# Start of the first layer: half of the opening modulation moved from Vector-engine dot products to TensorE row products, with new input layouts and a reordered load sequence

A Trainium2 kernel in Tile, reviewed for correctness before it was run.

## The reference

~~~python
import jax, jax.numpy as jnp
from jax import lax
import numpy as np
D_MODEL = 1024
BATCH = 1
SEQ = 512
DEPTH = 2
ATTN_WIDTH = D_MODEL // 2
HEAD_DIM = 64
N_ATTN_HEADS = ATTN_WIDTH // HEAD_DIM
CONV_WIDTH = D_MODEL - ATTN_WIDTH
CONV_K = 3
DILATED_BRANCHES = ((128, 1), (512, 4), (2048, 16))
BLOCK = 128
D_FF = 2816
N_SUB = 3
N_MOD = 3
IN_COLS = 3 * ATTN_WIDTH + 3 * CONV_WIDTH
EPS = 1e-6
NEG = -1e30
kernel_name = "hymba_dilated_attn_shortconv_macaron"
def _rmsnorm(x, g):
    xf = x.astype(jnp.float32)
    y = xf * lax.rsqrt(jnp.mean(xf * xf, axis=-1, keepdims=True) + EPS)
    return (y * g.astype(jnp.float32)).astype(x.dtype)
def _band_attention(q, k, v, span):
    n, L, h, hd = q.shape
    nb = L // BLOCK
    qb = q.reshape(n, nb, BLOCK, h, hd)
    kb = k.reshape(n, nb, BLOCK, h, hd)
    vb = v.reshape(n, nb, BLOCK, h, hd)
    zk = jnp.zeros_like(kb[:, :1])
    k2 = jnp.concatenate([jnp.concatenate([zk, kb[:, :-1]], axis=1), kb], axis=2)
    v2 = jnp.concatenate([jnp.concatenate([zk, vb[:, :-1]], axis=1), vb], axis=2)
    s = jnp.einsum('nbqhd,nbkhd->nbhqk', qb, k2).astype(jnp.float32) * (hd ** -0.5)
    qi = jnp.arange(BLOCK)[:, None] + BLOCK
    kj = jnp.arange(2 * BLOCK)[None, :]
    dist = qi - kj
    band = (dist >= 0) & (dist <= span)
    blk = jnp.arange(nb)[:, None, None]
    mask = band[None] & ((blk > 0) | (kj[None] >= BLOCK))
    s = jnp.where(mask[None, :, None], s, NEG)
    m = jnp.max(s, axis=-1, keepdims=True)
    p = jnp.exp(s - m)
    l = jnp.sum(p, axis=-1, keepdims=True)
    o = jnp.einsum('nbhqk,nbkhd->nbqhd', (p / l).astype(v.dtype), v2)
    lse = (m + jnp.log(l))[..., 0]
    return o.reshape(n, L, h, hd), lse.transpose(0, 1, 3, 2).reshape(n, L, h)
def _dilated_branch(q, k, v, window, dilation):
    b, s, h, hd = q.shape
    L = s // dilation
    Lp = -(-L // BLOCK) * BLOCK
    def to_res(t):
        t = t.reshape(b, L, dilation, h, hd).transpose(0, 2, 1, 3, 4).reshape(b * dilation, L, h, hd)
        return jnp.pad(t, ((0, 0), (0, Lp - L), (0, 0), (0, 0)))
    o, lse = _band_attention(to_res(q), to_res(k), to_res(v), window // dilation)
    o = o[:, :L].reshape(b, dilation, L, h, hd).transpose(0, 2, 1, 3, 4).reshape(b, s, h, hd)
    lse = lse[:, :L].reshape(b, dilation, L, h).transpose(0, 2, 1, 3).reshape(b, s, h)
    return o, lse
def _dilated_attention(q, k, v):
    outs, lses = [], []
    for window, dilation in DILATED_BRANCHES:
        o, lse = _dilated_branch(q, k, v, window, dilation)
        outs.append(o)
        lses.append(lse)
    wts = jax.nn.softmax(jnp.stack(lses, axis=-1), axis=-1)
    return jnp.einsum('bshr,rbshd->bshd', wts.astype(q.dtype), jnp.stack(outs, axis=0))
def _short_conv(u, w, bias):
    y = lax.conv_general_dilated(
        u, w[:, None, :].astype(u.dtype), window_strides=(1,),
        padding=((CONV_K - 1, 0),), dimension_numbers=('NWC', 'WIO', 'NWC'),
        feature_group_count=u.shape[-1])
    return y + bias
def _swiglu(h, w1, w2):
    g, up = jnp.split(h @ w1, 2, axis=-1)
    return (jax.nn.silu(g) * up) @ w2
def _mixer(h, w_in, q_g, k_g, conv_w, conv_b, w_out):
    b, s, _ = h.shape
    A, C = ATTN_WIDTH, CONV_WIDTH
    proj = h @ w_in
    q, k, v, gb, gc, u = jnp.split(proj, [A, 2 * A, 3 * A, 3 * A + C, 3 * A + 2 * C], axis=-1)
    q = _rmsnorm(q.reshape(b, s, N_ATTN_HEADS, HEAD_DIM), q_g)
    k = _rmsnorm(k.reshape(b, s, N_ATTN_HEADS, HEAD_DIM), k_g)
    v = v.reshape(b, s, N_ATTN_HEADS, HEAD_DIM)
    y_attn = _dilated_attention(q, k, v).reshape(b, s, A)
    y_conv = gb * _short_conv(gc * u, conv_w, conv_b)
    return jnp.concatenate([y_attn, y_conv], axis=-1) @ w_out
def setup_inputs(seed: int = 0) -> dict:
    key = jax.random.key(seed)
    ks = jax.random.split(key, 14)
    D = D_MODEL
    nrm = jax.random.normal
    return {
        "x": nrm(ks[0], (BATCH, SEQ, D), jnp.float32),
        "c": nrm(ks[1], (BATCH, D), jnp.float32),
        "w_ada": nrm(ks[2], (DEPTH, D, N_SUB * N_MOD * D), jnp.float32) * (0.5 * D ** -0.5),
        "b_ada": nrm(ks[3], (DEPTH, N_SUB * N_MOD * D), jnp.float32) * 0.02,
        "norm_g": 1.0 + 0.02 * nrm(ks[4], (DEPTH, N_SUB, D), jnp.float32),
        "w_in": nrm(ks[5], (DEPTH, D, IN_COLS), jnp.float32) * D ** -0.5,
        "q_norm_g": 1.0 + 0.02 * nrm(ks[6], (DEPTH, HEAD_DIM), jnp.float32),
        "k_norm_g": 1.0 + 0.02 * nrm(ks[7], (DEPTH, HEAD_DIM), jnp.float32),
        "conv_w": nrm(ks[8], (DEPTH, CONV_K, CONV_WIDTH), jnp.float32) * CONV_K ** -0.5,
        "conv_b": nrm(ks[9], (DEPTH, CONV_WIDTH), jnp.float32) * 0.02,
        "w_out": nrm(ks[10], (DEPTH, D, D), jnp.float32) * D ** -0.5,
        "ffn_w1": nrm(ks[11], (DEPTH, 2, D, 2 * D_FF), jnp.float32) * D ** -0.5,
        "ffn_w2": nrm(ks[12], (DEPTH, 2, D_FF, D), jnp.float32) * D_FF ** -0.5,
    }
def reference(x, c, w_ada, b_ada, norm_g, w_in, q_norm_g, k_norm_g, conv_w, conv_b,
              w_out, ffn_w1, ffn_w2):
    b = x.shape[0]
    for layer in range(DEPTH):
        mod = (jax.nn.silu(c) @ w_ada[layer] + b_ada[layer]).reshape(b, N_SUB, N_MOD, D_MODEL)
        shift = mod[:, :, 0, None, :]
        scale = mod[:, :, 1, None, :]
        gate = mod[:, :, 2, None, :]
        def ada(z, i):
            return _rmsnorm(z, norm_g[layer, i]) * (1.0 + scale[:, i]) + shift[:, i]
        x = x + 0.5 * gate[:, 0] * _swiglu(ada(x, 0), ffn_w1[layer, 0], ffn_w2[layer, 0])
        x = x + gate[:, 1] * _mixer(ada(x, 1), w_in[layer], q_norm_g[layer], k_norm_g[layer],
                                    conv_w[layer], conv_b[layer], w_out[layer])
        x = x + 0.5 * gate[:, 2] * _swiglu(ada(x, 2), ffn_w1[layer, 1], ffn_w2[layer, 1])
    return x
_drawn_inputs = setup_inputs
def setup_inputs(seed=0):
    import zlib
    import numpy as np
    out = dict(_drawn_inputs(seed))
    spreads = {}
    factors = {'norm_g': 3.993, 'q_norm_g': 34.151, 'k_norm_g': 34.321, 'conv_b': 29.23}
    for name, (base, spread) in spreads.items():
        noise = np.random.default_rng([zlib.crc32(name.encode()), seed]).standard_normal(out[name].shape)
        drawn = base * np.exp(spread * noise) if base else spread * noise
        out[name] = __import__('jax').numpy.asarray(drawn.astype(out[name].dtype))
    for name, factor in factors.items():
        out[name] = (out[name] * factor).astype(out[name].dtype)
    return out
~~~

## The kernel before

This version passed the check below.

Parts that the change does not touch are left out, as marked.

~~~python
import math
from contextlib import ExitStack, nullcontext
import numpy as np
import concourse.bass as bass
import concourse.tile as tile
from concourse import mybir
from concourse._compat import with_exitstack
F32 = mybir.dt.float32
F32R = mybir.dt.float32r
BF16 = mybir.dt.bfloat16
I32 = mybir.dt.int32
AF = mybir.ActivationFunctionType
ALU = mybir.AluOpType
AX = mybir.AxisListType
D = 1024
S = 512
DEPTH = 2
KD = D // 128
HEADS = 8
HD = 64
DFF = 2816
NF = DFF // 128
EPS = 1e-6
NEG = -1e30
NP = NF // 2
PARTS = ((0, 4), (4, 4), (8, 3))
MIXER = (("heads", 0), ("heads", 1), ("conv", 0), ("heads", 2), ("heads", 3), ("conv", 1), ("conv", 2), ("conv", 3))
SUMMED = 1536
ROOTED = 2560
DRAINED = 3328
PACE = 768
LATER = 2048
EARLY = 128
AHEAD = 2
LOADED = 2
SUMS = 2
MOVING = {2: 0, 1: 1, 3: 2, 5: 3, 7: 4, 6: 5, 4: 6, 11: 1, 12: 0, 13: 1, 14: 0, 21: 6, 22: 2, 23: 6, 24: 2}
SPLIT = 3
HALVES = (slice(0, 256), slice(256, 512))
# ... lines 40 to 76 left out
def trunk(ctx: ExitStack, tc: tile.TileContext, t: dict):
    nc = tc.nc
    PSUM = bass.MemoryType.PSUM
    base = ctx.enter_context(tc.tile_pool(name="base", bufs=1))
    wp = ctx.enter_context(tc.tile_pool(name="wp", bufs=1))
    tmp = ctx.enter_context(tc.tile_pool(name="tmp", bufs=1))
    psum = ctx.enter_context(tc.tile_pool(name="psum", bufs=1, space=PSUM))
    def acc_bank():
        return psum.tile([128, 512], F32, name="acc", tag="acc", bufs=6)
    def tp_bank(dt=F32):
        return psum.tile([128, 512], dt, name="tp", tag="tp", bufs=2)
    s_bank = acc_bank
    def half_kb(name):
        return tmp.tile([128, S], F32, name=name, tag="ev", bufs=8)
    def sums():
        return tmp.tile([128, S], F32, name="ssq", tag="ssq", bufs=1)
    cb = base.tile([128, D], F32, name="cb")
    x = [base.tile([128, S], F32, name=f"x{j}") for j in range(KD)]
    par = base.tile([128, t["par"].shape[1]], F32, name="par")
# ... lines 96 to 99 left out
    ident = base.tile([128, 128], F32, name="ident")
    mask = base.tile([128, 512], F32, name="mask")
    identr = base.tile([128, 128], F32R, name="identr")
    ones = base.tile([128, 1], F32, name="ones")
    nc.vector.memset(ones, 1.0)
    row = base.tile([1, 128], F32, name="row")
    nc.vector.memset(row, 1.0)
    qkg = base.tile([128, DEPTH, 4, HD], F32, name="qkg")
# ... lines 108 to 113 left out
    def raw_tile():
        return wp.tile([128, 1024], F32, name="raw", tag="raw", bufs=5)
# ... lines 116 to 119 left out
    def halves(key, raw, n=1024):
        pool, bufs = place.get(key, (wp, 4))
        hi = pool.tile([128, 1024], F32R, name="whi", tag="whi", bufs=bufs)[:, :n]
        lo = pool.tile([128, 1024], F32R, name="wlo", tag="wlo", bufs=bufs)[:, :n]
        nc.scalar.activation(hi, raw, AF.Copy)
        nc.vector.tensor_tensor(out=lo, in0=raw, in1=hi.bitcast(F32), op=ALU.subtract)
        return hi, lo
# ... lines 127 to 132 left out
    def load_unit(key, src, n):
# ... lines 134 to 140 left out
        if which == 1:
            b[11] = sum_pool[0].tile([128, 1024], F32, name="left", tag="left", bufs=3)
            nc.sync.dma_start(b[11], b11)
            return b[11]
        if which == 5:
            b["sum"] = sum_pool[0].tile([128, 1024], F32, name="sum", tag="sum", bufs=2)
            nc.sync.dma_start(b["sum"], b21)
            add_block(b["sum"], b22)
            return b["sum"]
        if which == 2:
            b[12] = load(b12)
            return b[12]
        return load(b22) if which == 4 else None
    def split_unit(key, raw, src, n):
        if key[0] != "w1" or key[4] > 10:
# ... lines 156 to 165 left out
        if which == 1:
            nc.scalar.activation(raw, raw, AF.Copy, scale=-1.0)
        elif which == 5:
            nc.vector.tensor_tensor(out=raw, in0=raw, in1=b[11], op=ALU.add)
# ... lines 170 to 174 left out
    lead = [AHEAD, LOADED, SUMS]
    hold = [len(order)]
    def fetch(upto):
        for i in range(min(upto + lead[1] + lead[2], len(order))):
            key, src, n = order[i]
            if i not in loaded and (i < upto + lead[1] or key[0] == "w1" and key[4] == 5):
                loaded[i] = load_unit(key, src, n)
        for i in range(len(fetched), min(upto, hold[0])):
            key, src, n = order[i]
            fetched.append(split_unit(key, loaded[i], src, n))
            loaded[i] = None
    used = [0]
    def weights(*key):
        i = used[0]
        used[0] += 1
        assert order[i][0] == key, (order[i][0], key)
        fetch(i + 1 + lead[0])
        return fetched[i]
    steps = []
    def after(columns, step):
        steps.append([columns, step])
    def tick(columns):
        if steps:
            steps[0][0] -= columns
            while steps and steps[0][0] <= 0:
                over, step = steps.pop(0)
                step()
# ... lines 202 to 209 left out
    def product(out, a, b, first, last):
        nc.tensor.matmul(out, a[0], b[0], start=first, stop=False)
        nc.tensor.matmul(out, a[0], b[1], start=False, stop=False)
        nc.tensor.matmul(out, a[1], b[0], start=False, stop=last)
    def shared_bulk(out, a, b, first):
        for i, (p, q) in enumerate(((a[0], b[0]), (a[0], b[1]), (a[1], b[0]))):
            nc.tensor.matmul(out, p, q, start=first and i == 0, stop=i == 2, skip_group_check=True)
        tick(out.shape[-1])
    mods = {}
    def mod_tile(l, s):
        raw = base.tile([128, 3, KD], F32, name=f"mod{l}{s}")
        fin = base.tile([128, 3, KD], F32, name=f"fin{l}{s}")
        mods[l, s] = raw, fin
        return raw, fin
    def ada_load(l, s, m, j):
        w = wp.tile([128, D], F32, name="ada", tag="ada", bufs=2)
        nc.sync.dma_start(w, t["w_ada"][l, (s * 3 + m) * KD + j])
        return w
    def ada_job(w, l, s, m, j):
        raw, _ = mods[l, s]
        nc.vector.scalar_tensor_tensor(w, w, 1.0, cb, op0=ALU.mult, op1=ALU.mult,
                                       accum_out=raw[:, m, j:j + 1])
    def ada_norm(l, s, j):
        raw, fin = mods[l, s]
        nc.vector.tensor_tensor(out=fin[:, 0:2, j], in0=raw[:, 0:2, j], in1=b_ada[:, l, s, 0:2, j], op=ALU.add)
        nc.vector.scalar_tensor_tensor(fin[:, 1, j], fin[:, 1, j], 1.0, norm_g[:, l, s, j],
                                       op0=ALU.add, op1=ALU.mult)
    def ada_gate(l, s):
        raw, fin = mods[l, s]
        nc.vector.tensor_tensor(out=fin[:, 2], in0=raw[:, 2], in1=b_ada[:, l, s, 2], op=ALU.add)
        if s != 1:
# ... lines 241 to 244 left out
    def next_job(n=1):
        for _ in range(n):
            if jobs:
                fetch_job(2)
                f, args = jobs.pop(0)
                w = ready.pop(0)
                with tc.issue_after(ended[0].ins) if ended else nullcontext():
                    f(*w, *args)
    def fetch_job(n):
        for f, args in jobs[len(ready):n]:
            ready.append([ada_load(*args)] if f is ada_job else [])
    def later(l, s):
        def gate(l, s):
            for j in range(KD):
                jobs.append((ada_job, (l, s, 2, j)))
            jobs.append((ada_gate, (l, s)))
        def norm(l, s):
            mod_tile(l, s)
            for j in range(KD):
                for m in range(2):
                    jobs.append((ada_job, (l, s, m, j)))
            jobs.append((ada_norm, (l, s, slice(0, KD))))
        if s == 0:
            gate(l, 0 if l == 0 else 1)
            if l == 0:
                norm(l, 1)
# ... lines 271 to 279 left out
    def rsqrt(ss, n, inv):
        def small(dt=F32):
            return tmp.tile([128, 8], dt, name="sm", tag="sm", bufs=24)[:, :n]
# ... lines 283 to 299 left out
        return joined(product(line(e, 0.375, -1.25), e), 1.875, y, ALU.add)
    def squares(acc, j, cols):
        if j == 0:
            nc.scalar.activation(acc[:, cols], x[j][:, cols], AF.Square)
            return
        sq = half_kb("sq")[:, :cols.stop - cols.start]
        nc.scalar.activation(sq, x[j][:, cols], AF.Square)
        nc.vector.tensor_tensor(out=acc[:, cols], in0=acc[:, cols], in1=sq, op=ALU.add)
    def inv_rms(acc, n):
        ss = tp_bank()
        for i in range(n):
            nc.tensor.matmul(ss[:, i:i + 1], acc[:, i * 128:(i + 1) * 128], ones, start=(i == 0), stop=(i == n - 1),
                             skip_group_check=True)
        return rsqrt(ss[:, 0:n], n, 1.0 / D)
    def spread(r, rb=None):
        n = r.shape[-1]
        rb = tp_bank() if rb is None else rb
        for i in range(n):
            nc.tensor.transpose(rb[:, i * 128:(i + 1) * 128], r[:, i:i + 1].to_broadcast([128, 128]), ident)
        return rb[:, :n * 128]
    def new_h():
        two = [base.tile([128, 14 * S], F32R, name="h", tag="h", bufs=2) for _ in range(2)]
# ... lines 322 to 326 left out
    def moving(h, k, which):
        o = MOVING[which] * 512
        return h[k][:, o:o + 256], h[k][:, o + 256:o + 512]
    def scaled(z, l, s, rb, cols, j):
        nc.vector.scalar_tensor_tensor(z, x[j][:, cols], mods[l, s][1][:, 1, j:j + 1], rb, op0=ALU.mult, op1=ALU.mult)
    def shifted(hi, lo, l, s, z, j):
        shift = mods[l, s][1][:, 0, j:j + 1]
        nc.scalar.activation(hi, z, AF.Identity, bias=shift)
        nc.vector.scalar_tensor_tensor(lo, z, shift, hi.bitcast(F32), op0=ALU.add, op1=ALU.subtract)
    def modulate(h, l, s, rb, cols, j):
        hh, hl = plain(h)
        z = half_kb("z")[:, :cols.stop - cols.start]
        scaled(z, l, s, rb, cols, j)
        shifted(hh[j][:, cols], hl[j][:, cols], l, s, z, j)
    class Blocks:
        def __init__(self, l, s, h, pool, first):
            self.l, self.s, self.h, self.pool = l, s, h, pool
            self.first = [v.rearrange("p (k i n) -> p k i n", k=2, i=2) for v in first]
            self.late = {}
            self.made = set()
        def shift(self, out, z, j):
            nc.scalar.activation(out, z, AF.Identity, bias=mods[self.l, self.s][1][:, 0, j:j + 1])
        def early(self, rb, k):
            z = half_kb("z").rearrange("p (i n) -> p i n", i=2)
            v = self.first[k // 2][:, k % 2]
            for i, j in enumerate((2 * k + 1, 2 * k)):
                scaled(z[:, i], self.l, self.s, rb, HALVES[0], j)
                self.shift(v[:, i], z[:, i], j)
            to = self.h[k][:, 0:1024].rearrange("p (c i n) -> p c i n", c=2, i=2)
# ... lines 356 to 362 left out
        def second(self, rb, two):
            b12, b22 = [self.pool.tile([128, S], F32, name="tv", tag="tv", bufs=4)
                        .rearrange("p (k n) -> p k n", k=2) for _ in range(2)]
            for i, v in enumerate((b12, b22)):
                for k in range(2):
                    j = 4 * two + 2 * k + i
                    scaled(v[:, k], self.l, self.s, rb, HALVES[1], j)
                    self.shift(v[:, k], v[:, k], j)
                self.put(two, 21 + i, v)
            self.late[two] = b12, b22, half_kb("t").rearrange("p (k n) -> p k n", k=2)
            self.made.update((p, two) for p in (21, 22, 23, 24, 3))
        def t1(self, two):
# ... lines 375 to 393 left out
    def split(hi, lo, v):
        nc.scalar.activation(hi, v, AF.Copy)
        return nc.vector.tensor_tensor(out=lo, in0=v, in1=hi.bitcast(F32), op=ALU.subtract)
    class Tail:
        blocks = []
        def __init__(self, l, s):
            self.l, self.s = l, s
            self.nl, self.ns = (l, s + 1) if s < 2 else (l + 1, 0)
            self.last = self.nl == DEPTH
            if not self.last:
                self.acc = sums()
        def add(self, j, ps, cols, done):
            gate = mods[self.l, self.s][1][:, 2, j:j + 1]
            nc.vector.scalar_tensor_tensor(x[j][:, cols], ps, gate, x[j][:, cols], op0=ALU.mult, op1=ALU.add)
            if done and self.last:
                nc.sync.dma_start(t["out"][j][:, cols], x[j][:, cols])
            elif done:
                squares(self.acc, j, cols)
        def run(self, ks, key, done, pool=None, side_by_side=0, late=None, then=None):
            ws = {}
            n = len(ks) + (late is not None)
            def products(ps, j, cols, which):
                for i in which:
                    a = [w[:, i * 128:(i + 1) * 128] for w in ws[j]]
                    bulk(ps, a, [v[:, cols] for v in ks[i]], i == 0, i == n - 1)
            def part(j, cols):
                ps = acc_bank()[:, :cols.stop - cols.start]
                products(ps, j, cols, range(n))
                self.add(j, ps, cols, done)
            full = KD - SPLIT if done else KD
            j0 = 0
            if side_by_side:
                banks = [acc_bank() for _ in range(2)]
                for j in range(2):
                    ws[j] = weights(*key, j)
                    products(banks[j], j, slice(0, S), range(n - side_by_side))
                if late:
                    ks.append(late())
                for j in range(2):
                    products(banks[j], j, slice(0, S), range(n - side_by_side, n))
                    self.add(j, banks[j], slice(0, S), done)
                if then:
                    then()
                j0 = 2
            for j in range(j0, full):
                if not done:
                    next_job()
                ws[j] = weights(*key, j)
                part(j, slice(0, S))
                if not done and j < KD - 1:
                    next_job()
            if full == KD:
                return None
            for j in range(full, KD):
                ws[j] = weights(*key, j)
            fetch(used[0] + (4 if key[0] == "out" else 4 - SPLIT))
            h = blocks = None
            if not self.last:
                h = new_h()
                blocks = Blocks(self.nl, self.ns, h, *pool()) if self.ns != 1 else None
            def norm(cols):
                r = []
                after(SUMMED, lambda: r.append(inv_rms(self.acc[:, cols], 2)))
                after(SUMMED if blocks and cols.start else ROOTED, lambda: r.append(spread(r[0])))
                return r
            def change(half, r):
# ... lines 460 to 462 left out
            for cols in HALVES:
# ... lines 464 to 471 left out
                if blocks:
                    for k in range(KD // 2):
                        after(EARLY, lambda k=k, r=r: blocks.early(r[1], k))
                else:
                    change(0, r)
            if blocks:
# ... lines 478 to 486 left out
    def evacuation(l, which, hid_pool):
# ... lines 488 to 493 left out
        def silu(v):
            nc.scalar.activation(v, v, AF.Silu)
        def added(n, i, bank):
            v = sums_of[n, i]
            nc.vector.tensor_tensor(out=v, in0=bank, in1=v, op=ALU.add)
            return v
        def copied(n, i):
            sums_of[n, i] = half_kb("ev")
            nc.scalar.activation(sums_of[n, i], banks[n, "a"], AF.Copy)
        def hidden(n, half, gate, up):
            v = half_kb("hid")
            nc.vector.tensor_tensor(out=v, in0=up, in1=gate, op=ALU.mult)
            if hid_pool:
                in_halves(n, half, v)
            else:
                waiting.append((n, half, v))
        def in_halves(n, half, v):
            if n not in hid:
                hp = hid_pool[0]
                hid[n] = [hp.tile([128, 2, S], F32R, name=m, tag=m, bufs=PARTS[0][1]) for m in ("hidh", "hidl")]
            a, b = [z[:, :, HALVES[half]] for z in hid[n]]
            ended[:] = [split(a, b, v.rearrange("p (f n) -> p f n", f=2))]
        def done(n, p):
# ... lines 517 to 532 left out
            elif p in (12, 22):
                sums_of[n, p] = half_kb("ev")
                nc.scalar.activation(sums_of[n, p], banks.pop((n, BANKS[p])), AF.Silu)
            elif p in (14, 24):
                hidden(n, p // 20, sums_of.pop((n, p - 2)), banks.pop((n, BANKS[p])))
        return banks, done, hid, opened
    BANKS = {1: "a", 6: "a", 7: "a", 4: "a", 2: "b", 5: "c", 3: "c",
             11: 11, 12: 11, 13: 21, 14: 21, 21: 12, 22: 12, 23: 22, 24: 22}
    kept = {}
    class Feed:
        def __init__(self, l, which, h, group, banks):
# ... lines 544 to 546 left out
            for n, p in group:
                if p == 11:
                    hold[0] = used[0] + 4
                self.ws.append(kept.pop(p) if p > 20 else weights("w1", l, which, n, p))
                if 10 < p < 20:
                    kept[p + 10] = self.ws[-1]
                if p in (1, 2, 5, 11, 13, 21, 23):
                    banks[n, BANKS[p]] = acc_bank()
                    self.opened.add((n, p))
        def step(self, k):
            for (n, p), w in zip(self.group, self.ws):
                while (2 < p < 10 or p > 20) and (p, k // 2) not in Tail.blocks[0].made:
                    steps.pop(0)[1]()
                for f in range(2):
                    o = (f * 4 + k) * 128
                    shared_bulk(self.banks[n, BANKS[p]][:, f * 256:f * 256 + 256], [v[:, o:o + 128] for v in w],
                                moving(self.h, k, p), (n, p) in self.opened and k == f == 0)
    def feed(l, which, h, group, banks, done):
        f = Feed(l, which, h, group, banks)
# ... lines 566 to 571 left out
    def release(last):
        if last:
            hold[0] = len(order)
            for two in range(2):
                after(LATER, lambda two=two: Tail.blocks[0].t4(two))
        else:
            hold[0] += 2
        fetch(used[0] + (AHEAD if last else 2))
    def ffn(l, s, h, carried, groups=()):
        which = s // 2
        tail = Tail(l, s)
        later(l, s)
        pool = []
        banks, done, hid, opened = evacuation(l, which, pool)
        todo = _ffn_order()
        if groups:
# ... lines 588 to 594 left out
        pool.append(stack.enter_context(tc.tile_pool(name="hid", bufs=1)))
        opened()
        for at, group in enumerate(todo):
            if group[0][0] != "part":
                feed(l, which, h, group, banks, done)
                if group[0][1] in (7, 3):
                    left = len(jobs) - (2 * KD - 1) * sum(g[0][0] == "part" and g[0][1] < len(PARTS) - 1 for g in todo[at:])
                    places = sum(g[0][1] in (7, 3) for g in todo[at:])
                    next_job(max(0, -(-left // places)))
# ... lines 604 to 607 left out
            def room():
                hp = pool[0]
                return (stack.enter_context(tc.tile_pool(name="next", bufs=1)),
                        [hp.tile([128, D], F32, name="hva", tag=m, bufs=PARTS[0][1]) for m in ("hidh", "hidl")])
            out = tail.run(ks, ("w2", l, which, p), p == len(PARTS) - 1, room, 2 if p == len(PARTS) - 1 else 0)
        assert not jobs, len(jobs)
        return out, stack
    def mixer(l, s, h):
# ... lines 616 to 618 left out
        def spare_part(name, n):
            i = turns[name]
            turns[name] = (i + 1) % (12 if name == "v" else 6)
            per = 3 * S // n
            return spare[i // per + (0 if name == "v" else 2)][:, i % per * n:i % per * n + n]
        tail = Tail(l, s)
        mix = ExitStack()
        mp = mix.enter_context(tc.tile_pool(name="mix", bufs=1))
        finished = set()
        y = {}
        def project(g):
            ws = [weights("qkv", l, g, u) for u in range(4)]
            qk, v = [], []
            for pair in ((0, 1), (2, 3)):
                if g == 0 and pair[0]:
                    flush()
                banks = [acc_bank()[:, :384] for _ in pair]
                for k in range(KD):
                    o = (k % 2) * 384
                    for b, ps in zip(pair, banks):
                        tb = slice(b * 128, (b + 1) * 128)
                        bulk(ps, (hh[k][:, tb], hl[k][:, tb]), [w[:, o:o + 384] for w in ws[k // 2]],
                             k == 0, k == KD - 1)
                ss = tmp.tile([128, 8], F32, name="sm", tag="sm", bufs=24)
                raw = []
                for i, ps in enumerate(banks):
                    sq = mp.tile([128, 256], F32, name="qq", tag="qq", bufs=2)
                    nc.scalar.activation(sq, ps[:, 0:256], AF.Square)
                    nc.vector.reduce_sum(ss[:, 4 * i:4 * i + 4], sq.rearrange("p (a h) -> p a h", h=HD), axis=AX.X)
                    vt = spare_part("v", 256).rearrange("p (i m h) -> p i m h", i=2, m=2)
                    split(vt[:, :, 0], vt[:, :, 1], ps[:, 256:384].rearrange("p (i h) -> p i h", h=HD))
                    v.append(vt)
                    qn = mp.tile([128, 256], F32, name="qn", tag="qn", bufs=3).rearrange("p (a h) -> p a h", h=HD)
                    nc.vector.tensor_tensor(out=qn, in0=ps[:, 0:256].rearrange("p (a h) -> p a h", h=HD),
                                            in1=qkg[:, l], op=ALU.mult)
                    raw.append(qn)
                r = rsqrt(ss, 8, 1.0 / HD)
                for i, qn in enumerate(raw):
                    nc.vector.tensor_tensor(out=qn, in0=qn, op=ALU.mult,
                                            in1=r[:, 4 * i:4 * i + 4, None].to_broadcast([128, 4, HD]))
                    qt = mp.tile([128, 6, 2, HD], F32R, name="qk", tag="qk", bufs=4)
                    split(qt[:, 0:2, 0], qt[:, 0:2, 1], qn[:, 0:2])
                    split(qt[:, 2:4], qt[:, 4:6], qn[:, 2:4, None, :].to_broadcast([128, 2, 2, HD]))
                    qk.append(qt)
            return qk, v
        def attend(g, qk, v):
            y[g] = mp.tile([128, S], F32, name="ya", tag="y", bufs=8)
# ... lines 666 to 671 left out
            def turn(b, i):
                half = b // 2
                if b % 2 == 0:
                    moved[half, i] = [mp.tile([128, 4, 256], F32R, name=n, tag=n, bufs=2) for n in ("ph", "pl")]
                    for z in moved[half, i]:
                        nc.gpsimd.memset(z[:, 2 * half + 1, 0:128].bitcast(F32), 0.0)
                p = probs.pop((b, i))
                pt = tp_bank()
                for c in range(b + 1):
                    nc.tensor.transpose(pt[:, c * 128:(c + 1) * 128], p[:, c * 128:(c + 1) * 128], ident)
                hi, lo = [z[:, 0:b + 1, (b % 2) * 128:(b % 2 + 1) * 128] for z in moved[half, i]]
                split(hi, lo, pt[:, :(b + 1) * 128].rearrange("p (c n) -> p c n", n=128))
            def weigh(half, i):
                ps = s_bank()[:, :256]
                n = 2 * half + 2
                for c in range(n):
                    for m, z in enumerate(moved[half, i]):
                        nc.tensor.matmul(ps, v[c][:, i], z[:, c], start=c == m == 0, stop=c == n - 1 and m == 1)
                rows, others = slice(64 * i, 64 * i + 64), slice(64 - 64 * i, 128 - 64 * i)
                out = y[g][rows, HALVES[half]]
                nc.scalar.activation(out, ps[others], AF.Copy)
                nc.vector.tensor_tensor(out=out, in0=ps[rows], in1=out, op=ALU.add)
            todo = [(lift, i, n) for n in range(3) for i in range(2)]
            todo += [(soften, b, i) for b in range(2) for i in range(2)]
# ... lines 696 to 699 left out
            for n, (f, *args) in enumerate(todo):
                after(PACE if n else DRAINED, lambda f=f, args=args: f(*args))
            after(0, lambda: finished.add(g))
        def stack(qk, c):
            ps = tp_bank(F32R)
            for b in range(4):
                nc.tensor.transpose(ps[:, b * 128:(b + 1) * 128], qk[b][:, c], identr)
            st = spare_part("abb", S)
            nc.scalar.activation(st, ps.bitcast(F32), AF.Copy)
            return st
        def softmax(b, stacks):
            a, b1, b2 = stacks
            w = (b + 1) * 128
            n = max(w, 256)
            ps = s_bank()
            nc.tensor.matmul(ps[:, :n], a[:, b * 128:w], b1[:, :n], start=True, stop=False)
            nc.tensor.matmul(ps[:, :n], a[:, b * 128:w], b2[:, :n], start=False, stop=True)
            p = half_kb("p")[:, :w]
            m = tmp.tile([128, 8], F32, name="sm", tag="sm", bufs=24)
            nc.vector.tensor_tensor_reduce(out=p, in0=ps[:, :w], in1=mask[:, 512 - w:], scale=-1.0,
                                           scalar=3.0e38, op0=ALU.add, op1=ALU.min, accum_out=m[:, 0:1])
            nc.scalar.activation(p, p, AF.Exp, bias=m[:, 0:1], scale=-1.0, accum_out=m[:, 1:2])
# ... lines 722 to 724 left out
        def conv(j):
            ps = [None] * 3
            for c in (2, 1, 0):
                w = weights("gcu", l, j, c)
                p = acc_bank()
                for k in range(KD):
                    bulk(p, [v[:, k * 128:(k + 1) * 128] for v in w], (hh[k], hl[k]), k == 0, k == KD - 1)
                ps[c] = p
            gb, gc, u = ps
            cu = mp.tile([128, S + 2], F32, name="cu", tag="cu", bufs=1)
            nc.gpsimd.memset(cu[:, 0:2], 0.0)
            nc.scalar.activation(cu[:, 2:], u, AF.Copy)
            nc.vector.tensor_tensor(out=cu[:, 2:], in0=gc, in1=cu[:, 2:], op=ALU.mult)
            yt = mp.tile([128, S], F32, name="yc", tag="y", bufs=8)
            cw = conv_w[:, l, j]
            nc.scalar.activation(yt, cu[:, 2:], AF.Identity, bias=conv_b[:, l, j:j + 1], scale=cw[:, 2:3])
            nc.vector.scalar_tensor_tensor(yt, cu[:, 1:S + 1], cw[:, 1:2], yt, op0=ALU.mult, op1=ALU.add)
            nc.vector.scalar_tensor_tensor(yt, cu[:, 0:S], cw[:, 0:1], yt, op0=ALU.mult, op1=ALU.add)
            nc.vector.tensor_tensor(out=yt, in0=gb, in1=yt, op=ALU.mult)
            y[4 + j] = yt
        for kind, n in MIXER:
            if kind == "heads":
                attend(n, *project(n))
            else:
                conv(n)
        while finished < {0, 1, 2}:
            steps.pop(0)[1]()
        ks = []
        yh, yl = hh, hl
        yh[0], yl[0] = [tmp.tile([128, S], F32R, name="y0", tag="ev", bufs=8) for _ in range(2)]
        def halved(i, k):
            split(yh[i], yl[i], y[k])
            return yh[i], yl[i]
        for i, k in enumerate((4, 5, 6, 7, 0, 1, 2)):
            ks.append(halved(i, k))
        stack = ExitStack()
        op = []
        def last_heads():
            flush()
            return halved(KD - 1, 3)
        def room():
            mix.close()
            open_sums()
            op.append(stack.enter_context(tc.tile_pool(name="out", bufs=1)))
            for j in range(KD - SPLIT, KD):
                place["out", l, j] = op[0], SPLIT
        return tail.run(ks, ("out", l), True, lambda: (op[0], first_tiles(op[0])), 1, last_heads, room), stack
    def first_tiles(pool):
        return [pool.tile([128, D], F32, name="hva", tag="hva", bufs=2) for _ in range(2)]
    def open_sums():
        sum_stack.append(ExitStack())
        sum_pool[:] = [sum_stack[0].enter_context(tc.tile_pool(name="sum", bufs=1))]
    sum_stack = []
    mod_tile(0, 0)
    open_sums()
    stack = ExitStack()
    sp = stack.enter_context(tc.tile_pool(name="start", bufs=1))
    ada = []
    def load_ada():
        ada.append(sp.tile([128, 2, D], F32, name="ada", tag="ada", bufs=3))
        nc.sync.dma_start(ada[-1], t["w_ada"][0, 0:2 * KD].rearrange("(m j) p n -> j p m n", m=2)[len(ada) - 1])
    c = [half_kb("c")[0:1] for _ in range(2)]
    for half in range(2):
        nc.sync.dma_start(c[half], t["c"][:, half * 512:half * 512 + 512])
    load_ada()
    for j in range(KD):
        nc.sync.dma_start(x[j], t["xT"][j])
        if j == 3:
            nc.sync.dma_start(ident, t["ident"])
            nc.sync.dma_start(par, t["par"])
    load_ada()
    lead[:] = 0, 0, 0
    fetch(4)
    for half in range(2):
        ps = acc_bank()
        cols = slice(half * 512, half * 512 + 512)
        nc.tensor.matmul(ps, row, c[half], start=True, stop=True)
        nc.scalar.activation(cb[:, cols], ps, AF.Silu)
    for m in range(2):
        ada_job(ada[0][:, m], 0, 0, m, 0)
    acc = sums()
    for j in range(KD):
        squares(acc, j, slice(0, S))
    load_ada()
    load_ada()
    rb = spread(inv_rms(acc, 4), acc_bank())
    h = new_h()
    first = Blocks(0, 0, h, sp, first_tiles(sp))
    Tail.blocks[:] = [first]
    def side_by_side(banks, done):
        plain_groups = _ffn_order()[:4]
        feeds = [Feed(0, 0, h, sum(plain_groups[i:i + 2], []), banks) for i in (0, 2)]
        for k in range(KD // 2):
            for j in (2 * k, 2 * k + 1):
                for m in range(2) if j else ():
                    ada_job(ada[j][:, m], 0, 0, m, j)
                if j and len(ada) < KD:
                    load_ada()
            ada_norm(0, 0, slice(2 * k, 2 * k + 2))
            first.early(rb[:, 0:256], k)
            feeds[0].step(k)
            if k % 2:
                first.second(rb[:, 256:512], k // 2)
                feeds[1].step(k - 1)
                feeds[1].step(k)
        lead[:] = AHEAD, LOADED, SUMS
        for step in (first.t1, first.t2, first.t3):
            for two in range(2):
                after(LATER, lambda step=step, two=two: step(two))
        for group in plain_groups:
            for n, p in group:
                done(n, p)
        release(True)
        late_constants()
    groups = (side_by_side, 4)
    for l in range(DEPTH):
        for s in range(3):
            if s == 1:
                stack.close()
                sum_stack.pop().close()
                h, stack = mixer(l, s, h)
            else:
                h, stack = ffn(l, s, h, stack, groups)
                groups = ()
    stack.close()
    sum_stack.pop().close()
def _mask():
    p = np.arange(128)[:, None]
    s = np.arange(512)[None, :]
    dist = 384 + p - s
    n = np.zeros((128, 512), np.int64)
    for window, dilation in ((128, 1), (512, 4), (2048, 16)):
        n += (dist >= 0) & (dist <= window) & (dist % dilation == 0)
    return np.where(n > 0, np.log(np.maximum(n, 1)), NEG).astype(np.float32)
def _laid_out(inp):
    c = np.ascontiguousarray
    a = {k: np.asarray(v) for k, v in inp.items()}
    out = {}
    out["c"] = c(a["c"].reshape(1, D))
    out["xT"] = c(a["x"][0].T.reshape(KD, 128, S))
    out["w_ada"] = c(a["w_ada"].transpose(0, 2, 1).reshape(DEPTH, 72, 128, D))
    out["par"] = c(np.concatenate([
        a["b_ada"].reshape(DEPTH * 72, 128).T,
        a["norm_g"].reshape(DEPTH * 3 * KD, 128).T,
        a["conv_w"].reshape(DEPTH, 3, 4, 128).transpose(3, 0, 2, 1).reshape(128, 24),
        a["conv_b"].reshape(DEPTH * 4, 128).T], axis=1))
    out["ident"] = np.eye(128, dtype=np.float32)
    out["mask"] = _mask()
    q, k = a["q_norm_g"], a["k_norm_g"]
    out["qkg"] = c(np.stack([q, q, k, k], axis=1).reshape(1, DEPTH * 4 * HD))
    w = a["w_in"]
    qkv = w[:, :, :1536].reshape(DEPTH, 4, 2, 128, 3, 4, 128)
    out["w_qkv"] = c(qkv.transpose(0, 5, 1, 3, 2, 4, 6).reshape(DEPTH, 4, 4, 128, 768))
    gcu = w[:, :, 1536:].reshape(DEPTH, KD, 128, 3, 4, 128)
    out["w_gcu"] = c(gcu.transpose(0, 4, 3, 2, 1, 5).reshape(DEPTH, 4, 3, 128, D))
    wo = a["w_out"].reshape(DEPTH, KD, 128, KD, 128)
    wo = np.concatenate([wo[:, 4:], wo[:, :4]], axis=1)
    out["w_out"] = c(wo.transpose(0, 3, 2, 1, 4).reshape(DEPTH, KD, 128, D))
    w1 = a["ffn_w1"].reshape(DEPTH, 2, KD // 2, 2, 128, 2, NP, 2, 128)
    out["w1"] = c(w1.transpose(0, 1, 6, 5, 3, 4, 7, 2, 8).reshape(DEPTH, 2, NP, 4, 128, D))
    w2 = a["ffn_w2"].reshape(DEPTH, 2, NF, 128, KD, 128)
    wa = w2[:, :, :16].reshape(DEPTH, 2, 2, 8, 128, KD, 128)
    out["w2a"] = c(wa.transpose(0, 1, 2, 5, 4, 3, 6).reshape(DEPTH, 2, 2, KD, 128, D))
    out["w2b"] = c(w2[:, :, 16:].transpose(0, 1, 4, 3, 2, 5).reshape(DEPTH, 2, KD, 128, 768))
    return out
def kernel(**inputs):
    import concourse.bacc as bacc
    from concourse.bass_utils import run_bass_kernel_spmd as run
    nc = bacc.Bacc("TRN2", target_bir_lowering=False, num_devices=1, dynamic_dma_scratch_size=1024)
    arrays, aps = {}, {}
    for name, a in _laid_out(inputs).items():
        arrays[f"in_{name}"] = a
        aps[name] = nc.dram_tensor(f"in_{name}", a.shape, F32, kind="ExternalInput").ap()
    aps["out"] = nc.dram_tensor("out_0", (KD, 128, S), F32, kind="ExternalOutput").ap()
    with tile.TileContext(nc) as tc:
        trunk(tc, aps)
    r = run(nc, [arrays], core_ids=[0])
    out = r.results[0]["out_0"]
    return np.ascontiguousarray(out.reshape(D, S).T)[None]
~~~

## The change

The first feed-forward cannot start until the shift and scale of its norm exist, and the Vector engine computed all sixteen 128-wide blocks of them from transposed `w_ada` rows. The change computes blocks 0 to 3 of both on TensorE: `silu(c)` in column form is the stationary operand, a new `w_mod` layout streams past it, and the resulting 512-wide rows are turned back into per-partition columns by one-element matmuls. Blocks 4 to 7 stay on the Vector engine and now load while the first blocks are already being multiplied. The start pool trades one `ada` buffer for two smaller row buffers, and the first weight loads move behind the rows.

~~~diff
--- before.py
+++ after.py
@@ -780,48 +780,70 @@
     stack = ExitStack()
     sp = stack.enter_context(tc.tile_pool(name="start", bufs=1))
     ada = []
     def load_ada():
-        ada.append(sp.tile([128, 2, D], F32, name="ada", tag="ada", bufs=3))
-        nc.sync.dma_start(ada[-1], t["w_ada"][0, 0:2 * KD].rearrange("(m j) p n -> j p m n", m=2)[len(ada) - 1])
+        j = KD // 2 + len(ada)
+        ada.append(sp.tile([128, 2, D], F32, name="ada", tag="ada", bufs=2))
+        nc.sync.dma_start(ada[-1], t["w_ada"][0, 0:2 * KD].rearrange("(m j) p n -> j p m n", m=2)[j])
+    ccol = sp.tile([128, KD], F32, name="ccol")
+    nc.sync.dma_start(ccol, t["ccol"])
     c = [half_kb("c")[0:1] for _ in range(2)]
     for half in range(2):
         nc.sync.dma_start(c[half], t["c"][:, half * 512:half * 512 + 512])
-    load_ada()
     for j in range(KD):
         nc.sync.dma_start(x[j], t["xT"][j])
         if j == 3:
             nc.sync.dma_start(ident, t["ident"])
             nc.sync.dma_start(par, t["par"])
-    load_ada()
+    rows = {}
+    for m in (1, 0):
+        rows[m] = []
+        for k in range(KD // 2):
+            pool, name = ((sp, "adar"), (wp, "ada"))[k % 2]
+            rows[m].append(pool.tile([128, 1024], F32, name=name, tag=name, bufs=2).rearrange("p (i n) -> p i n", i=2))
+            nc.sync.dma_start(rows[m][-1], t["w_mod"][m, k])
+    nc.scalar.activation(ccol, ccol, AF.Silu)
     lead[:] = 0, 0, 0
-    fetch(4)
     for half in range(2):
         ps = acc_bank()
         cols = slice(half * 512, half * 512 + 512)
         nc.tensor.matmul(ps, row, c[half], start=True, stop=True)
         nc.scalar.activation(cb[:, cols], ps, AF.Silu)
-    for m in range(2):
-        ada_job(ada[0][:, m], 0, 0, m, 0)
     acc = sums()
     for j in range(KD):
         squares(acc, j, slice(0, S))
+    rb = spread(inv_rms(acc, 4), acc_bank())
+    flat = {}
+    for m in (1, 0):
+        ps = acc_bank()[0:1]
+        for k in range(KD):
+            nc.tensor.matmul(ps, ccol[:, k:k + 1], rows[m][k // 2][:, k % 2], start=k == 0, stop=k == KD - 1)
+        flat[m] = half_kb("row")[0:1]
+        nc.scalar.activation(flat[m], ps, AF.Copy)
+    fetch(4)
     load_ada()
     load_ada()
-    rb = spread(inv_rms(acc, 4), acc_bank())
+    ps = tp_bank()
+    for m in (1, 0):
+        for j in range(KD // 2):
+            nc.tensor.matmul(ps[:, m * 4 + j:m * 4 + j + 1], flat[m][:, j * 128:j * 128 + 128], row[:, 0:1],
+                             start=m == 1 and j == 0, stop=True, skip_group_check=True)
+    nc.scalar.activation(mods[0, 0][0][:, 0:2, 0:KD // 2], ps[:, 0:8].rearrange("p (m j) -> p m j", m=2), AF.Copy)
+    ada_norm(0, 0, slice(0, KD // 2))
     h = new_h()
     first = Blocks(0, 0, h, sp, first_tiles(sp))
     Tail.blocks[:] = [first]
     def side_by_side(banks, done):
         plain_groups = _ffn_order()[:4]
         feeds = [Feed(0, 0, h, sum(plain_groups[i:i + 2], []), banks) for i in (0, 2)]
         for k in range(KD // 2):
-            for j in (2 * k, 2 * k + 1):
-                for m in range(2) if j else ():
-                    ada_job(ada[j][:, m], 0, 0, m, j)
-                if j and len(ada) < KD:
-                    load_ada()
-            ada_norm(0, 0, slice(2 * k, 2 * k + 2))
+            if k > 1:
+                for j in (2 * k, 2 * k + 1):
+                    for m in range(2):
+                        ada_job(ada[j - KD // 2][:, m], 0, 0, m, j)
+                    if len(ada) < KD // 2:
+                        load_ada()
+                ada_norm(0, 0, slice(2 * k, 2 * k + 2))
             first.early(rb[:, 0:256], k)
             feeds[0].step(k)
             if k % 2:
                 first.second(rb[:, 256:512], k // 2)
@@ -862,8 +884,11 @@
     out = {}
     out["c"] = c(a["c"].reshape(1, D))
     out["xT"] = c(a["x"][0].T.reshape(KD, 128, S))
     out["w_ada"] = c(a["w_ada"].transpose(0, 2, 1).reshape(DEPTH, 72, 128, D))
+    wm = a["w_ada"][0, :, :2 * D].reshape(KD // 2, 2, 128, 2, D)[..., :S]
+    out["w_mod"] = c(wm.transpose(3, 0, 2, 1, 4))
+    out["ccol"] = c(a["c"].reshape(KD, 128).T)
     out["par"] = c(np.concatenate([
         a["b_ada"].reshape(DEPTH * 72, 128).T,
         a["norm_g"].reshape(DEPTH * 3 * KD, 128).T,
         a["conv_w"].reshape(DEPTH, 3, 4, 128).transpose(3, 0, 2, 1).reshape(128, 24),
~~~

## The check

The check is the build for the chip, then a run in the instruction-level simulator with its race detector on. The run must end, and the outputs must be finite and agree with the reference within bounds. The ways it can end:

A. it passes
B. a data race: two accesses to the same memory (SBUF, PSUM or DRAM) that nothing orders, a PSUM bank conflict among them
C. a semaphore race: a wait that different increments can meet, or an increment or clear that is not ordered with a wait and can change what the wait sees
D. deadlock or hang: instructions wait on each other for ever, whether the build finds the cycle, the simulator stops, or the run times out
E. NaN or inf turns up in an output or on the way
F. wrong values: finite, but they differ from the reference by more than the check allows
G. a read of memory that was never written or still holds another tile's data, or an access out of bounds
H. the build refuses the kernel: no space, an operand or instruction that the hardware rules do not allow, or a check of the builder such as low-precision accumulation
I. the chip stops the program with an error

## The review, before the run

**Layout of the new inputs.** `w_ada[0, :, :2*D]` is reshaped to `(4, 2, 128, 2, D)`, so a row is `k*256 + i*128 + p` and the fourth axis is shift (0) or scale (1). After `transpose(3, 0, 2, 1, 4)`, `t["w_mod"][m, k]` is `[128, 2, 512]`, which matches the rearranged tile. `rows[m][k // 2][:, k % 2]` is then input rows `k*128 + p`. `ccol[p, k]` is `c[k*128 + p]`, so the contraction matches. Keeping 512 columns gives exactly blocks 0 to 3.

**Row back to columns.** `flat[m][:, j*128:j*128+128]` is `[1,128]` and `row[:, 0:1]` is a one on the same partition. The product puts element `j*128 + p` on partition p, column `m*4 + j`. The Copy reads `ps[:, 0:8]` as `(m j)` into `raw[:, 0:2, 0:4]`. Shapes and order agree, and all eight columns are written.

**PSUM bits.** In the shared `tp` bank only the first matmul issued (m=1, j=0, column 4) has `start`. It clears the bank's written bits, and each other column is written once and so overwrites. The Trainium skill's page "PSUM — Partial Sum Buffer" allows this for disjoint columns, and `inv_rms` already does it. The two 8-step row groups have `start=k == 0` and `stop=k == KD - 1`, each in its own `acc` bank of exactly 512 fp32.

**PSUM slots.** First writes of `acc` run cb, cb, `rb`, row 1, row 0: five of six slots. The two row banks are released by their Copy before the feeds need theirs, and `rb` was held across the feeds before too.

**Row buffers.** Each tag (`adar`, `ada`) has four tiles over two slots. The m=0 loads wait for the m=1 matmuls. Those need `ccol`, the m=1 rows and a bank, and nothing queued behind the m=0 loads. Writing past the slot count before the readers are traced is already normal here: a `qkv` group fetches four units plus `AHEAD` before its first matmul. Later `ada_load` tiles have the same size and follow in order.

**`ada` trips.** `load_ada` takes `j = 4 + len(ada)` before the append. Two calls give blocks 4 and 5. At k=2 two more give 6 and 7, each after both jobs on the tile whose slot it takes. `ada[j - KD // 2]` indexes 0 to 3. Two buffers suffice.

**Order against consumers.** `early(k)` and `second` for k=0,1 use blocks 0 to 3, finished by `ada_norm(0, 0, slice(0, KD // 2))`. k=2 and k=3 finish 4-5 and 6-7 first, and `second(…, 1)` runs at k=3. `mod00` is written in disjoint columns.

**`ev` slots.** The two `row` tiles join c, c and seven squares in order and are released by the column matmuls. Only partition 0 is written and only partition 0 is read.

**Space, the least trusted place.** `sp` was 24 KiB `ada` + 8 KiB `hva` + 8 KiB `tv`. It is now 16 + 8 + 8 + 8 KiB plus 32 bytes of `ccol`. From the visible tiles, base is about 85.5 kB, `wp` 61.4, `tmp` 19.2, `sum` 20.5 and `sp` 41.0, or 227.6 kB. Against 224 KiB less 1 KiB of scratch (about 228,200 bytes), about 500 bytes remain. Lines left out could use some of that, but 32 bytes should fit.

**Numerics.** Both new products are plain F32, as the `cb` product already was. The second multiplies by one. Agreement with the Vector sum should be at fp32 rounding level. The large q and k gains make attention sensitive, but the old summation order was equally arbitrary.

**Names.** `pool`, `name`, `rows` and `flat` become locals of `trunk`; no visible nested function reads them free.

Chances: A 0.88, B 0.01, C 0.01, D 0.02, E 0.01, F 0.02, G 0.01, H 0.03, I 0.01.

Forecast: A

## The result

The version passed the check. It also gave the right result on a Trainium2 chip.

## Which parts matter

Each of these was run through the same check:

- the change without its part at lines 808 to 810 (from `load_ada()`) of the kernel before: read memory that it had not written, or went out of bounds ("RuntimeError: Attempt to read data for sbuf tensor fin00_86 (id: 23) accessed memory that's uninitialized")

## Why

The version ended, agreed with the reference and raised no race, so each place below did hold. The reasons are read from the code except where a run is named.

**Blocks 0 to 3 must be finished before their first reader.** The loop used to call `ada_norm(0, 0, slice(2 * k, 2 * k + 2))` on every trip. Now `if k > 1:` skips trips 0 and 1. `ada_norm(0, 0, slice(0, KD // 2))`, placed before the loop, fills those columns of the `fin` tile for `first.early(rb[:, 0:256], k)` and `first.second`.

The run with the part at lines 808 to 810 left out decides this. The new text there holds the row products and that `ada_norm`; without it the loop still skips the first two trips. The simulator stopped on `fin00`, the tile made by `base.tile([128, 3, KD], F32, name=f"fin{l}{s}")`, as uninitialized. So no other line had filled the bytes read there; the message names the tile alone, and the code shows which columns they are. The run removes the whole part at once and does not separate its lines.

**Values of the rows.** A row of `w_ada` has index `k*256 + i*128 + p`, and `wm.transpose(3, 0, 2, 1, 4)` gives `[m][k]` tiles of `[128, 2, 512]`. `rows[m][k // 2][:, k % 2]` therefore holds the same 128 inputs as `ccol[:, k:k + 1]`. A swap of the two 2-sized axes would keep every shape legal and pair the wrong numbers (not run).

**Rows back to columns.** The matmul for `(m, j)` writes column `m * 4 + j`, and the Copy reads `"p (m j) -> p m j"` with `m=2`. The loop visits m=1 first, but the column number does not depend on visiting order. `start=m == 1 and j == 0` is on the first matmul issued. Every other column is written once, after the bits were cleared, and so overwrites. A start on column 0 in m-ascending terms would come after four writes and leave all four of them without a clear before them (not run).

**Two slots for four row tiles per tag.** In code order the m=0 `dma_start` calls stand first, and the m=1 matmuls that hold the slots stand later. The m=0 loads wait for those matmuls. The matmuls need only `ccol`, the m=1 rows and an `acc` bank, and all their loads are queued ahead on `nc.sync`. The `spread` in between needs `x` and `ident`, also queued ahead. Had the `ccol` load stood after the rows, it would have stood behind the blocked loads in code order, and the argument would have rested on the scheduler moving that ready load ahead (not run).

**Two `ada` buffers.** The two calls before the loop load blocks 4 and 5, by `j = KD // 2 + len(ada)`. At k=2 each block's two jobs precede the `load_ada()` that takes its slot; k=3 loads nothing, since `len(ada)` is 4. Without the offset in `load_ada`, `ada[j - KD // 2]` would hold blocks 0 to 3 and give finite wrong values (not run).

**Space.** The start pool goes from 40 KiB to 40 KiB plus 32 bytes of `ccol`, because one 8 KiB `ada` buffer pays for two 4 KiB `adar` buffers. The build accepted it; the exact margin is not shown.

The evidence does not settle whether the change saves time, nor how close the outputs lie to the bounds.

## On a chip

A simulator pass by itself leaves open whether the chip's own fp32 products and timing agree with it. For this version the stated result is that it gave the right result on a Trainium2 chip; no more than that is shown. How often it was run there, and how fast it was, rest on nothing shown.

## The review in hindsight

The forecast was right. The step that the run with a part left out bears on is "Order against consumers", which followed blocks 0 to 3 to `ada_norm(0, 0, slice(0, KD // 2))` and checked that trips 2 and 3 finish their own blocks before `early` and `second`. The run with the part left out failed at just that dependence, on `fin00`.

The slot argument for the m=0 row loads also asked the right question, namely what the holders need and whether any of it is queued behind the waiters. It leaned partly on the `qkv` fetches as a precedent, but it also listed the holders' needs, so it did not depend on that.

The space sum named the least trusted place. The build accepted the kernel, and the firm part of that argument was the small difference of 32 bytes against a version that had built. The absolute margin of about 500 bytes stays unconfirmed.

## What to carry to other kernels

When the producer of per-block values moves out of a loop, list the blocks that the loop now skips and find the one line that fills each before its first reader; in the run with that line's part left out, the simulator stopped on an uninitialized tile. When several one-column matmuls share a PSUM bank, put the clearing start on the first one issued in that bank and quadrant and on none after it, whatever column it writes, as the Trainium skill's page "PSUM — Partial Sum Buffer" says for groups on disjoint columns.
